# A change to a kernel

A Trainium2 kernel in Tile for eight cores. Each change is traced through the code before it is run; then its result is given, and at the end why.

## The inputs

From the reference program:

~~~python
D_MODEL = 1024
BATCH = 1
SEQ = 256
DEPTH = 1
HEAD_DIM = 64
N_HEADS_MOBA = 8
N_HEADS_RWKV = 8
W_MOBA = N_HEADS_MOBA * HEAD_DIM
W_RWKV = N_HEADS_RWKV * HEAD_DIM
MOBA_BLOCK = 256
MOBA_TOPK = 3
Q_CHUNK = 32
NUM_BUCKETS = 32
MAX_DISTANCE = 1024
D_FF = 2816
DECAY_LORA = 64
AAA_LORA = 64
GATE_LORA = 160
RMS_EPS = 1e-6
GN_EPS = HEAD_DIM * 1e-5
IN_COLS = 3 * W_MOBA + 3 * W_RWKV + 2 * D_MODEL
kernel_name = "hybrid_moba_rwkv7_macaron"
_drawn_inputs = setup_float32
def setup_float32(seed: int = 0) -> dict:
    key = jax.random.key(0)
    ks = iter(jax.random.split(key, 48))
    L, D = DEPTH, D_MODEL
    nrm = lambda shape, s: s * jax.random.normal(next(ks), shape, jnp.float32)
    uni = lambda shape, lo, hi: jax.random.uniform(next(ks), shape, jnp.float32, lo, hi)
    return {
        "x": jax.random.normal(next(ks), (BATCH, SEQ, D), jnp.float32),
        "rel_bias": nrm((NUM_BUCKETS, N_HEADS_MOBA), 0.1),
        "norm_ffn1": 1.0 + nrm((L, D), 0.05),
        "ffn1_gate": _dense(next(ks), (L, D, D_FF), D),
        "ffn1_up": _dense(next(ks), (L, D, D_FF), D),
        "ffn1_down": _dense(next(ks), (L, D_FF, D), D_FF),
        "norm_mix": 1.0 + nrm((L, D), 0.05),
        "w_in": _dense(next(ks), (L, D, IN_COLS), D),
        "mix_rkv": uni((L, 3, W_RWKV), 0.0, 1.0),
        "mix_wag": uni((L, 3, D), 0.0, 1.0),
        "w_lora_a": _dense(next(ks), (L, D, DECAY_LORA), D),
        "w_lora_b": _dense(next(ks), (L, DECAY_LORA, W_RWKV), DECAY_LORA, 0.1),
        "w0": uni((L, W_RWKV), -6.5, -1.5),
        "a_lora_a": _dense(next(ks), (L, D, AAA_LORA), D),
        "a_lora_b": _dense(next(ks), (L, AAA_LORA, W_RWKV), AAA_LORA, 0.1),
        "a0": nrm((L, W_RWKV), 0.1),
        "g_lora_a": _dense(next(ks), (L, D, GATE_LORA), D),
        "g_lora_b": _dense(next(ks), (L, GATE_LORA, W_RWKV), GATE_LORA),
        "k_k": 0.85 + nrm((L, W_RWKV), 0.05),
        "k_a": 1.0 + nrm((L, W_RWKV), 0.05),
        "r_k": nrm((L, N_HEADS_RWKV, HEAD_DIM), 0.1),
        "ln_x_w": 1.0 + nrm((L, W_RWKV), 0.05),
        "ln_x_b": nrm((L, W_RWKV), 0.02),
        "proj_a": _dense(next(ks), (L, W_MOBA, D), W_MOBA),
        "proj_b": _dense(next(ks), (L, W_RWKV, D), W_RWKV),
        "w_out": _dense(next(ks), (L, D, D), D),
        "norm_ffn2": 1.0 + nrm((L, D), 0.05),
        "ffn2_gate": _dense(next(ks), (L, D, D_FF), D),
        "ffn2_up": _dense(next(ks), (L, D, D_FF), D),
        "ffn2_down": _dense(next(ks), (L, D_FF, D), D_FF),
        "norm_final": 1.0 + nrm((D,), 0.05),
    }
def setup_float32(seed=0):
    import zlib
    import numpy as np
    out = dict(_drawn_inputs(seed))
    spreads = {}
    factors = {'rel_bias': 6.669,
     'w_lora_a': 8.0,
     'w_lora_b': 8.0,
     'a_lora_a': 4.762,
     'a_lora_b': 4.783,
     'a0': 4.563,
     'k_k': 5.559,
     'k_a': 3.994,
     'ln_x_w': 4.118,
     'ln_x_b': 8.0,
     'norm_ffn2': 2.935}
    for name, (base, spread) in spreads.items():
        noise = np.random.default_rng([zlib.crc32(name.encode()), seed]).standard_normal(out[name].shape)
        drawn = base * np.exp(spread * noise) if base else spread * noise
        out[name] = __import__('jax').numpy.asarray(drawn.astype(out[name].dtype))
    for name, factor in factors.items():
        out[name] = (out[name] * factor).astype(out[name].dtype)
    return out
def setup_inputs():
    return {k: jnp.asarray(v).astype(jnp.bfloat16) for k, v in setup_float32(0).items()}
~~~

## The kernel

This version passes the check below. Parts that the changes do not touch are left out, as marked.

~~~python
import math
import numpy as np
import ml_dtypes
import concourse.bass as bass
import concourse.tile as tile
from concourse import mybir
C8 = ("core_a", "core_b", "hbm")
def input_shard_spec():
    return {
        "rel_bias": (None, C8),
        "ffn1_gate": (None, None, C8),
        "ffn1_up": (None, None, C8),
        "ffn1_down": (None, None, C8),
        "ffn2_gate": (None, None, C8),
        "ffn2_up": (None, None, C8),
        "ffn2_down": (None, None, C8),
        "mix_rkv": (None, None, C8),
        "w_lora_a": (None, C8, None),
        "a_lora_a": (None, C8, None),
        "w_lora_b": (None, None, C8),
        "a_lora_b": (None, None, C8),
        "g_lora_b": (None, None, C8),
# ... lines 23 to 36 left out
BF = mybir.dt.bfloat16
F32 = mybir.dt.float32
OP = mybir.AluOpType
ACTF = mybir.ActivationFunctionType
KAP = 0.5 * math.exp(-0.5)
NEG = -1e30
def _bucket(d):
    if d < 16:
        return d
    starts = [16, 21, 27, 35, 46, 59, 77, 99, 128, 166, 216]
    b = 15
    for s in starts:
        if d >= s:
            b += 1
    return b
def _consts():
# ... lines 53 to 57 left out
    def add(name, m):
        nonlocal off
        full = np.zeros((128, m.shape[1]), np.float32)
        full[: m.shape[0]] = m
        cols[name] = (off, m.shape[1])
        off += m.shape[1]
        mats.append(full)
    add("eye", eye)
    add("two", 2.0 * eye)
    bd = eye.copy()
    bd[:64, :64] -= 1.0 / 64
    bd = bd[:, :64].copy()
    bd2 = np.zeros((128, 128), np.float32)
    bd2[:64, :64] = bd[:64]
# ... lines 72 to 75 left out
    blk[64:, 64:] = 1.0 / 64
    add("mean64", blk)
    bc = np.zeros((128, 2), np.float32)
    bc[:64, 0] = 1.0
# ... lines 80 to 94 left out
def kernel(tc, ins, outs):
    nc = tc.nc
    V, A, PE, SP, PL = nc.vector, nc.scalar, nc.tensor, nc.sync, nc.gpsimd
# ... lines 98 to 100 left out
    NC = carr.shape[1]
    CE = 256
    CM = cc_["lm4"][0]
    Wd = ins
    with tc.sbuf_pool(name="sb", bufs=1) as pool, tc.psum_pool(name="ps", bufs=1) as pp, \
            tc.tile_pool(name="dr", bufs=1, space=bass.MemoryType.DRAM) as dp, tc.manual_schedule():
        def sb(name, shape, dt=BF):
            return pool.tile(shape, dt, name=name)
        def ps(tag, name, shape, dt=F32):
            return pp.tile(shape, dt, tag=f"b{tag}", name=name)
        def mm(out, l, r, start, stop):
            PE.matmul(out, lhsT=l, rhs=r, start=start, stop=stop, skip_group_check=True)
        def lnexp():
            A.preload_act_table_set("natural_log_exp_and_others")
        MS = [(0, 128), (128, 128), (256, 96)]
        rA = [sb(f"rA{m}", [w, 8, 256]) for m, (o, w) in enumerate(MS)]
        rB = [sb(f"rB{m}", [w, 8, 256]) for m, (o, w) in enumerate(MS)]
        recv2t = sb("recv2", [128, 8, 288])
        recv2 = recv2t[:, :, 32:288]
        recg = sb("recg", [128, 8, 64])
        lwa = sb("lwa", [128, 8, 128])
# ... lines 122 to 128 left out
        HV = [slice(0, 128), slice(128, 256)]
        slots = {}
        for h in range(2):
            for m in range(3):
                slots["A", h, m] = rA[m][:, :, HV[h]]
                slots["B", h, m] = rB[m][:, :, HV[h]]
            slots["2", h] = recv2[:, :, HV[h]]
            slots["4", h] = recv4[:, :, HV[h]]
            slots["5", h] = recv5[:, :, HV[h]]
# ... lines 138 to 146 left out
        A.dma_start(out=cst[:, 0:CE], in_=cdram[:, 0:CE])
        SP.dma_start(out=row1[:], in_=Wd["norm_ffn1"][0, :].rearrange("(f p) -> f p", p=128))
        SP.dma_start(out=xt[:, 1, :], in_=Wd["x"][0, 128:256, :])
        lnexp()
        def cn(name, rows=128):
            o, w = cc_[name]
            return cst[0:rows, o:o + w]
# ... lines 154 to 159 left out
        def hcols(m):
            return bass.DynSlice(m, 128, step=2) if m < 2 else slice(256, 352)
        def load_down(tag, d, gate=None):
            v = d[0, :, :].rearrange("(r c) f -> c r f", r=8)
            t01 = sb(f"d{tag}01", [128, 8, 256])
            t2 = sb(f"d{tag}2", [96, 8, 128])
            if gate is not None:
                for t in (t01, t2):
                    V.tensor_copy(t[0:1, 0, 0:1], gate)
            SP.dma_start(out=t01[:], in_=d[0, :, :].rearrange("(r c) f -> r c f", r=8)[:, 0:256, :].rearrange("r (j m) f -> j r (m f)", m=2))
            SP.dma_start(out=t2[:], in_=v[256:352, :, :])
            return [t01[:, :, 0:128], t01[:, :, 128:256], t2[:]]
# ... lines 172 to 210 left out
        lb = sb("lb", [128, 64])
        w6 = sb("w6", [128, 8, 384])
        lgb1 = sb("lgb1", [128, 64])
        lgb2 = sb("lgb2", [32, 64])
# ... lines 215 to 221 left out
        def load_w6(i):
            SP.dma_start(out=w6[:, :, 64 * i:64 * i + 64], in_=win[:, :, bass.ds(pid * 64 + W6OFF[i], 64)])
        incs = {}
        def gather(key, src):
            incs[key] = cc.remote_dma_broadcast_einops(slots[key], src, remote_sem=cc.sems[names.index(key)], repeat="R p f -> S p R f")
        def wait(key):
            cc.wait_inc(cc.sems[names.index(key)], incs[key], acquire=[slots[key]])
        wcount = [0]
        def warm(bank, dep, n):
            wcount[0] += 1
            pw_ = ps(bank, f"warm{wcount[0]}", [128, 256])
            for _ in range(n):
                mm(pw_[0:128, :], dep[:, 0:128], dep, True, True)
        warm(3, zer[:], 8)
        psv = ps(2, "psv", [128, 16], BF)
        PE.transpose(psv[:, 0:8], row1[:], cn("eye")[0:8, 0:8])
        V1 = sb("V1", [128, 8], F32)
        junk = sb("junk", [128, 1024])
# ... lines 240 to 250 left out
        for i in range(2):
            for f4 in range(2):
                pt = ps(4 + 2 * i + f4, f"pt{i}{f4}", [128, 4, 128])
                for j in range(4):
                    f = 4 * f4 + j
                    PE.matmul(pt[:, j, :], lhsT=xt[:, i, 128 * f:128 * f + 128], rhs=cn("eye"), start=True, stop=True)
                if i == 1 and f4 == 1:
                    for t in range(2):
                        V.tensor_scalar(dg[:, t, :], cn("eye"), rs1[:, t:t + 1], None, OP.mult)
                V.tensor_tensor(hT[:, 4 * f4:4 * f4 + 4, 128 * i:128 * i + 128], pt[:], V1[:, 4 * f4:4 * f4 + 4].unsqueeze(2).to_broadcast([128, 4, 128]), OP.mult)
        rn1 = sb("rn1", [128, 256], F32)
        def ffn_bank(tag, h, m):
            return ps(3 * h + m, f"gu{tag}{h}{m}", [128, 2, 128])
        def ffn_mm(p, h, m, j, src, wgt, ks=range(8)):
            o, w = MS[m]
            for k in ks:
                mm(p[0:w, j, :], wgt[:, k, hcols(m)], src[:, k, HV[h]], j == 0 and k == 0, k == 7)
        def ffn_us(tag, h, m, p, rstd):
            o, w = MS[m]
            us = sb(f"us{tag}{h}{m}", [128, 2, 128])
            sv = sb(f"sv{tag}{h}{m}", [128, 128])
            V.tensor_tensor(us[0:w, :, :], p[0:w, :, :], rstd[0:w, HV[h]].unsqueeze(1).to_broadcast([w, 2, 128]), OP.mult)
            A.activation(sv[0:w, :], us[0:w, 0, :], ACTF.Silu)
            return tag, h, m, us, sv
        def ffn_hd(t):
            tag, h, m, us, sv = t
            o, w = MS[m]
            hd = sb(f"hid{tag}{h}{m}", [w, 128])
            V.tensor_tensor(hd[:], us[0:w, 1, :], sv[0:w, :], OP.mult)
            gather((tag, h, m), hd[:])
            return hd
        def down(tag, h, rr, dw, pd, start):
            for m in range(3):
                wait((tag, h, m))
                for r in range(8):
                    mm(pd[:], dw[m][:, r, :], rr[m][:, r, HV[h]], start and m == 0 and r == 0, m == 2 and r == 7)
        gu = {}
        for h in range(2):
            for m in range(3):
                gu[h, m] = ffn_bank("A", h, m)
        for ks in (range(4), range(4, 8)):
            for m in range(3):
                ffn_mm(gu[0, m], 0, m, 0, hT, g1w, ks)
        prx = ps(6, "prx", [128, 256])
        for i in range(2):
            PE.matmul(prx[:, 128 * i:128 * i + 128], lhsT=onesb[:], rhs=dg[:, i, :], start=True, stop=True)
        V.tensor_copy(rn1[:], prx[:])
        for m in range(2):
            ffn_mm(gu[1, m], 1, m, 0, hT, g1w)
        us = {}
        for m in range(2):
            ffn_mm(gu[0, m], 0, m, 1, hT, u1w, range(4))
        def up(h, m):
            ffn_mm(gu[h, m], h, m, 1, hT, u1w, range(4, 8) if h == 0 and m < 2 else range(8))
            us[h, m] = ffn_us("A", h, m, gu[h, m], rn1)
        up(0, 0)
        up(0, 1)
        ffn_hd(us[0, 0])
        up(0, 2)
        ffn_hd(us[0, 1])
        up(1, 0)
        ffn_hd(us[0, 2])
        up(1, 1)
        ffn_hd(us[1, 0])
        ffn_hd(us[1, 1])
        pv2 = ps(0, "pv2", [128, 32], BF)
        ffn_mm(gu[1, 2], 1, 2, 0, hT, g1w)
        up(1, 2)
        hd = ffn_hd(us[1, 2])
        PE.transpose(pv2[:, 0:27], rows[:], cn("eye")[0:27, 0:27])
        gather("L", lws[:])
        lnexp()
        VB = sb("VB", [128, 27], F32)
        V.tensor_copy(VB[:], pv2[:, 0:27])
        pss = ps(1, "pss", [128, 16])
        for h in range(2):
            PE.matmul(pss[64 * h:64 * h + 64, 0:10], lhsT=srow[:], rhs=cn("eye")[0:10, 0:10], start=True, stop=True)
        VS = sb("VS", [128, 16], F32)
        V.tensor_copy(VS[:, 0:10], pss[:, 0:10])
        rbw = sb("rbw", [33, 128])
        V.tensor_copy(rbw[:], rb[:].to_broadcast([33, 128]))
        px = [ps(6 + h, f"px1{h}", [128, 128]) for h in range(2)]
        for h in range(2):
            mm(px[h][:], xt[:, h, bass.ds(ppid * 128, 128)], cn("two"), True, False)
        pv = ps(2, "pv", [128, 384])
        m1b = sb("m1b", [128, 24])
        m2b = sb("m2b", [128, 24])
        m1 = sb("m1", [128, 24], F32)
        V.tensor_scalar(m1[:], VB[:, 3:27], -1.0, 1.0, OP.mult, OP.add)
        V.tensor_copy(m2b[:], VB[:, 3:27])
        V.tensor_copy(m1b[:], m1[:])
        lw2 = sb("lw2", [128, 8, 128])
        def fold_wa(eng, dst, mv, a, k0=0, k1=8):
            eng.tensor_tensor(dst[:, k0:k1, 64 * a:64 * a + 64], lwa[:, k0:k1, 64 * a:64 * a + 64], mv[:, 8 * a + k0:8 * a + k1].unsqueeze(2).to_broadcast([128, k1 - k0, 64]), OP.mult)
        VH = sb("VH", [128, 3], F32)
        V.tensor_scalar(VH[:, 2:3], VB[:, 1:2], 0.5, None, OP.mult)
        V.tensor_scalar(VS[:, 10:13], VS[:, 7:10], -1.0, 1.0, OP.mult, OP.add)
        V.tensor_scalar(VS[:, 13:14], VS[:, 3:4], 0.5, None, OP.mult)
        V.tensor_scalar(VS[:, 14:15], VS[:, 3:4], -0.5, 1.0, OP.mult, OP.add)
        V.tensor_scalar(VH[:, 0:2], VS[:, 0:2], 0.5, None, OP.mult)
        rk_b = sb("rk_b", [128, 64])
        V.tensor_copy(rk_b[:], VS[:, 6:7].to_broadcast([128, 64]))
        V.memset(recv2t[:, :, 0:32], 0.0)
        V.memset(rmt[:, 0:32], 0.0)
        V.memset(tgx[:], 0.0)
        gvec = sb("gvec", [128, 384])
        gdr = dp.tile([128, 384], BF, name="gdr")
        x1f = sb("x1f", [128, 256])
        x1g = sb("x1g", [128, 256])
        x1q = sb("x1q", [128, 256])
        x1fg = sb("x1fg", [128, 256], F32)
        def partial(sq, bank, key):
            pq = ps(bank, f"pq{key}", [128, 2])
            for j in range(2):
                PE.matmul(pq[:, j:j + 1], lhsT=sq[:, 128 * j:128 * j + 128], rhs=onecol[:], start=True, stop=True)
            sp_ = sb(f"sp{key}", [128, 2])
            V.tensor_copy(sp_[:], pq[:])
            gather(key, sp_[:])
        down("A", 0, rA, d1w, px[0], False)
        V.tensor_scalar(x1g[:, HV[0]], px[0][:], 0.5, VB[:, 0:1], OP.mult, OP.mult)
        gather(("2", 0), x1g[:, HV[0]])
        A.activation(x1q[:, HV[0]], px[0][:], ACTF.Square, scale=0.5)
        down("A", 1, rA, d1w, px[1], False)
        V.tensor_scalar(x1g[:, HV[1]], px[1][:], 0.5, VB[:, 0:1], OP.mult, OP.mult)
        gather(("2", 1), x1g[:, HV[1]])
        A.activation(x1q[:, HV[1]], px[1][:], ACTF.Square, scale=0.5)
        wait("L")
        V.tensor_copy(w6[0:1, 0, :].rearrange("p (s c) -> p s c", c=64)[:, :, 0], x1g[0:1, 128:134])
        fold_wa(V, lw2, m2b, 0, 0, 4)
        partial(x1q, 5, "s2")
        V.tensor_copy(cst[0:1, CE:CE + 1], x1g[0:1, 0:1])
        fold_wa(V, lw2, m2b, 0, 4, 8)
        fold_wa(V, lw2, m2b, 1)
        PE.matmul(pv[:], lhsT=rbw[:], rhs=ohs[:], start=True, stop=True)
        for h in range(2):
            A.activation(x1f[:, HV[h]], px[h][:], ACTF.Copy, scale=0.5)
        A.dma_start(out=lb[0:64, :], in_=Wd["w_lora_b"][0, :, :])
        A.dma_start(out=lb[64:128, :], in_=Wd["a_lora_b"][0, :, :])
        A.copy(gvec[:], pv[:])
        load_w6(0)
        load_w6(1)
        for i in (2, 3, 4):
            load_w6(i)
        SP.dma_start(out=cst[:, CE:CM], in_=cdram[:, CE:CM])
        load_w6(5)
        lpid = PL.partition_id()
        wait(("2", 0))
        HS = [slice(0, 64), slice(64, 128)]
        CS = [slice(0, 128), slice(128, 256)]
        def mm8(out, w, src, start=True, stop=True, ks=range(8)):
            for k in ks:
                mm(out, w[:, k, :], src[:, k, :], start and k == 0, stop and k == 7)
        pwa = [ps(0, "pwa0", [128, 256]), ps(1, "pwa1", [128, 256])]
        def pwa_mm(h, i):
            w_ = (lwa, lw2)[i]
            for k in range(8):
                mm(pwa[i][:, HV[h]], w_[:, k, :], recv2[:, k, HV[h]], h == 0 and k == 0, h == 1 and k == 7)
        def rstd_bc(tag, s_, bank):
            l_ = sb(f"ls{tag}", [128, 2], F32)
            r_ = sb(f"rc{tag}", [128, 2], F32)
            A.activation(l_[:], s_[:], ACTF.Ln, scale=1.0 / 1024, bias=eps[:, 0:1])
            A.activation(r_[:], l_[:], ACTF.Exp, scale=-0.5)
            dd = sb(f"dd{tag}", [128, 2, 128])
            pr = ps(bank, f"pr{tag}", [128, 256])
            for j in range(2):
                V.tensor_scalar(dd[:, j, :], cn("eye"), r_[:, j:j + 1], None, OP.mult)
                PE.matmul(pr[:, 128 * j:128 * j + 128], lhsT=onesb[:], rhs=dd[:, j, :], start=True, stop=True)
            return pr, r_
# ... lines 419 to 426 left out
        G = sb("G", [128, 256])
# ... lines 428 to 445 left out
        V.memset(rmc[0:64, 0:1], 1.0)
        A.copy(rm, prm[:])
        A.copy(rmc[64:128, :], prm[64:128, 127:256])
        A.copy(rmc[0:64, 1:129], prm[0:64, 0:128])
        A.preload_act_table_set("exp_and_others")
        def split_start(bank, name, n):
            p = ps(bank, name, [128, n, 129])
            mm(p[:, :, 0], zer[:, 0:128], zer[:, 0:n], True, False)
            return p
        def split_proj(p, i, c0, src):
            for k in range(8):
                mm(p[0:64, i, 1:129], w6[:, k, c0:c0 + 64], src[:, k, 0:128], False, k == 7)
                mm(p[64:128, i, 0:129], w6[:, k, c0:c0 + 64], src[:, k, 127:256], False, k == 7)
        pk = split_start(2, "pk", 1)
        split_proj(pk, 0, 0, recv2)
        prv = split_start(3, "prv", 2)
        split_proj(prv, 0, 64, recv2)
        pka = ps(4, "pka", [128, 256])
        kav = sb("kav", [128, 256])
        pq_ = ps(2, "pqa", [64, 256])
        qa = sb("qa", [64, 256])
        wa1 = sb("wa1", [128, 256])
        wa2 = sb("wa2", [128, 257])
        V.memset(wa2[:, 0:1], 0.0)
        cx = sb("cx", [128, 129], F32)
        V.memset(cx[:, 0:1], -128.0)
        V.tensor_tensor(wa1[:], pwa[0][:], rm[:], OP.mult)
        V.tensor_tensor(wa2[:, 1:257], pwa[1][:], rm[:], OP.mult)
        V.tensor_tensor(wa1[:], wa1[:], wa2[:, 1:257], OP.subtract)
        hwa = sb("hwa", [128, 256])
        V.tensor_tensor(hwa[:], wa1[:], wa2[:, 0:256], OP.add)
        A.activation(hwa[0:64, :], hwa[0:64, :], ACTF.Tanh)
        pzw = ps(5, "pzw", [128, 128])
        pza = ps(7, "pza", [128, 128])
        for c in range(2):
            PE.matmul(pza[64 * c:64 * c + 64, :], lhsT=lb[64:128, :], rhs=hwa[64:128, 128 * c:128 * c + 128], start=True, stop=True)
        for c in range(2):
            PE.matmul(pzw[64 * c:64 * c + 64, :], lhsT=lb[0:64, :], rhs=hwa[0:64, 128 * c:128 * c + 128], start=True, stop=True)
        split_proj(prv, 1, 128, recv2)
        tk = sb("tk", [128, 129])
        uk = sb("uk", [128, 129])
        kmix = sb("kmix", [128, 128])
        thw = sb("thw", [128, 128], F32)
        tha = sb("tha", [128, 128])
        V.tensor_tensor(tk[:], pk[:, 0, :], rmc[:], OP.mult)
        trv = sb("trv", [128, 2, 129])
        V.tensor_scalar(uk[:], tk[:], VS[:, 8:9], None, OP.mult)
        A.activation(thw[:], pzw[:], ACTF.Tanh, scale=0.5, bias=VH[:, 0:1])
        A.activation(tha[:], pza[:], ACTF.Tanh, scale=0.5, bias=VH[:, 1:2])
        V.scalar_tensor_tensor(kmix[:], tk[:, 1:129], VS[:, 11:12], uk[:, 0:128], OP.mult, OP.add)
        kkr = sb("kkr", [128, 128])
        V.tensor_scalar(kkr[:], kmix[:], VS[:, 2:3], None, OP.mult)
        V.tensor_tensor_scan(cx[:, 1:129], thw[:], ones[:], -128.0, OP.add, OP.add)
        E = sb("E", [128, 129])
        Ef = sb("Ef", [128, 1], F32)
        Ei = sb("Ei", [128, 128])
        kk2 = sb("kk2", [128, 128])
        A.activation(kk2[:], kkr[:], ACTF.Square)
        A.activation(E[:], cx[:], ACTF.Exp, scale=-KAP)
        A.activation(Ei[:], cx[:, 1:129], ACTF.Exp, scale=KAP)
        pn = ps(0, "pn", [128, 2])
        PE.matmul(pn[:], lhsT=kk2[:], rhs=cn("bcol"), start=True, stop=True)
        mm8(pka[:], w6[:, :, 192:320], recv2, ks=range(0, 3))
        nmx = sb("nmx", [128, 2], F32)
        nn = sb("nn", [128, 2], F32)
        aa = sb("aa", [128, 128])
        V.tensor_scalar(aa[:], tha[:], 0.5, 0.5, OP.mult, OP.add)
        kka = sb("kka", [128, 128])
        V.tensor_tensor(kka[:], kkr[:], aa[:], OP.mult)
        ar = sb("ar", [128, 2, 128])
        V.scalar_tensor_tensor(ar[:, 0, :], kkr[:], -1.0, E[:, 0:128], OP.mult, OP.mult)
        bt = sb("bt", [128, 128])
        V.tensor_scalar(nmx[:], pn[:], 1e-24, None, OP.max)
        V.tensor_tensor(bt[:], kka[:], Ei[:], OP.mult)
        V.reciprocal(nn[:], nmx[:])
        V.tensor_tensor(trv[:], prv[:], rmc[:].unsqueeze(1).to_broadcast([128, 2, 129]), OP.mult)
        hm = sb("hm", [128, 8, 33])
        xg = sb("xg", [128, 8, 32])
        own = bass.ds(lpid * 32 + 31, 33)
        PL.tensor_tensor(hm[:], recv2t[:, :, own], rmt[:, own].unsqueeze(1).to_broadcast([128, 8, 33]), OP.mult)
        PL.tensor_tensor(xg[:], hm[:, :, 0:32], hm[:, :, 1:33], OP.subtract)
        PL.tensor_tensor(xg[:], xg[:], m2b[:, 16:24].unsqueeze(2).to_broadcast([128, 8, 32]), OP.mult)
        PL.tensor_tensor(xg[:], xg[:], hm[:, :, 1:33], OP.add)
        f1 = sb("f1", [128, 128])
        kp = sb("kp", [128, 128])
        kt = sb("kt", [128, 128])
        PL.tensor_scalar(f1[:], tha[:], VS[:, 13:14], VS[:, 14:15], OP.mult, OP.add)
        PL.tensor_tensor(kp[:], kmix[:], f1[:], OP.mult)
        PL.tensor_tensor(kt[:], kp[:], Ei[:], OP.mult)
        Bm = [sb(f"Bm{c}", [128, 256]) for c in range(2)]
        T = [sb(f"T{c}", [128, 2, 128]) for c in range(2)]
        Xs = [sb(f"Xs{c}", [128, 128]) for c in range(2)]
        tm = [sb(f"tm{c}", [128, 128]) for c in range(2)]
        pbs = [ps(6 + c, f"pb{c}", [128, 128]) for c in range(2)]
        for c in range(2):
            PE.matmul(pbs[c][:], lhsT=bt[HS[c], :], rhs=ar[HS[c], 0, :], start=True, stop=True)
        mm8(pka[:], w6[:, :, 192:320], recv2, ks=range(3, 8))
        pTs = [ps(c, f"pT{c}", [128, 2, 128]) for c in range(2)]
        for c in range(2):
            for j in range(2):
                mm(pTs[c][:, j, :], cn("eye"), cn("eye"), j == 0, False)
        urv = sb("urv", [128, 2, 129])
        rce = sb("rce", [128, 2], F32)
        A.activation(urv[:, 0, :], trv[:, 0, :], ACTF.Copy, scale=VS[:, 7:8])
        for c in range(2):
            V.scalar_tensor_tensor(tm[c][:], pbs[c][:], nn[:, c:c + 1], cn("um1"), OP.mult, OP.mult)
        for c in range(2):
            V.scalar_tensor_tensor(Bm[c][:, 0:128], pbs[c][:], nn[:, c:c + 1], cn("us"), OP.mult, OP.mult)
        for c in range(2):
            mm(pTs[c][:, 0, :], tm[c][:], cn("eye"), False, True)
            mm(pTs[c][:, 1, :], cn("eye"), tm[c][:], False, True)
            A.copy(T[c][:], pTs[c][:])
        A.activation(urv[:, 1, :], trv[:, 1, :], ACTF.Copy, scale=VS[:, 9:10])
        A.copy(kav[64:128, :], pka[64:128, :])
        mm8(pq_[:], w6[:, :, 320:384], recv2, ks=range(0, 2))
        rmix = sb("rmix", [128, 128])
        V.scalar_tensor_tensor(rmix[:], trv[:, 0, 1:129], VS[:, 10:11], urv[:, 0, 0:128], OP.mult, OP.add)
        V.tensor_tensor(ar[:, 1, :], rmix[:], E[:, 1:129], OP.mult)
        def level(m, fd=(), fm=(), fe=()):
            pX = [ps(6 + c, f"pX{m}{c}", [128, 128]) for c in range(2)]
            pY = [ps(c, f"pY{m}{c}", [128, 2, 128]) for c in range(2)]
            for c in range(2):
                PE.matmul(pX[c][:], lhsT=Bm[c][:, 0:128], rhs=T[c][:, 0, :], start=True, stop=True)
                V.tensor_tensor(Xs[c][:], pX[c][:], cn(f"lm{m}"), OP.mult)
            for c in range(2):
                if m < 64:
                    mm(pY[c][:], cn("eye"), T[c][:], True, False)
                else:
                    mm(pY[c][:, 1, :], cn("eye"), T[c][:, 1, :], True, False)
            for f in fd:
                f()
            for c in range(2):
                if m < 64:
                    mm(pY[c][:, 0, :], T[c][:, 1, :], Xs[c][:], False, True)
                mm(pY[c][:, 1, :], Xs[c][:], T[c][:, 1, :], False, True)
                if m < 64:
                    A.copy(T[c][:], pY[c][:])
                else:
                    A.copy(T[c][:, 1, :], pY[c][:, 1, :])
                for f in (fm if c == 0 else fe):
                    f()
        bh = sb("bh", [128, 2, 128])
        DC = math.exp(-128.0 * KAP)
        def d_bh():
            V.tensor_scalar(Ef[:], E[:, 128:129], DC, None, OP.mult)
            V.tensor_scalar(bh[64:128, 0, :], bt[0:64, :], Ef[0:64, :], None, OP.mult)
            V.tensor_scalar(bh[64:128, 1, :], kt[0:64, :], Ef[0:64, :], None, OP.mult)
            PL.tensor_tensor(rkp[:], rmix[:], kp[:], OP.mult)
        vmix = sb("vmix", [128, 128])
        rkp = sb("rkp", [128, 128])
        VC = sb("VC", [128, 2, 64])
        VA = sb("VA", [128, 2, 64])
        Km = [sb(f"Km{c}", [128, 256]) for c in range(2)]
        usui = cst[:, cc_["us"][0]:cc_["us"][0] + 256]
        Pn = sb("Pn", [128, 2, 256])
        mx = sb("mx", [128, 2], F32)
        sm = sb("sm", [128, 2], F32)
        rc = sb("rc", [128, 2], F32)
        Ls = [sb(f"L{i}", [128, 128 * (i + 1)], F32) for i in range(2)]
        Pe = [sb(f"Pe{i}", [128, 128 * (i + 1)]) for i in range(2)]
        PT = sb("PT", [128, 3, 128])
        Ya = sb("Ya", [128, 128])
        XB = sb("XB", [128, 256])
        XK = sb("XK", [128, 256])
        W = sb("W", [128, 4, 64])
        sgx = sb("sgx", [128, 64])
        tab = sb("tab", [128, 2, 256], F32)
        bank = {}
        bulk_list = []
        def mk_gab():
            pgab = bank["pgab"] = ps(2, "pgab", [128, 2, 256])
            for j in range(2):
                for k in range(8):
                    bulk_list.append((pgab[:, j, :], wgab[:, k, 128 * j:128 * j + 128], recv2[:, k, :], j == 0 and k == 0, k == 7))
        def bulk(n):
            for _ in range(min(n, len(bulk_list))):
                mm(*bulk_list.pop(0))
        def d_ka():
            V.tensor_tensor(kav[0:64, :], pka[0:64, :], rm[0:64, :], OP.mult)
            V.tensor_scalar(rce[:], rcm[:], 0.125, None, OP.mult)
        def d_uv():
            PL.tensor_scalar(vmix[:], trv[:, 1, 1:129], VS[:, 12:13], None, OP.mult)
            PL.tensor_tensor(vmix[:], vmix[:], urv[:, 1, 0:128], OP.add)
        def p_km():
            bank["km"] = [ps(5, "pkm0", [128, 256]), ps(3, "pkm1", [128, 256])]
            for c in range(2):
                PE.matmul(bank["km"][c][:], lhsT=kt[HS[c], :], rhs=ar[HS[c], :, :], start=True, stop=True)
        def d_km(c):
            V.tensor_tensor(Km[c][:], bank["km"][c][:], usui, OP.mult)
        def p_s():
            pS = bank["pS"] = ps(4, "pS", [128, 2, 256])
            for i in range(2):
                n = 128 * (i + 1)
                PE.matmul(pS[:, i, 0:n], lhsT=qa[:, CS[i]], rhs=kav[0:64, 0:n], start=True, stop=True)
        def d_s(i):
            pS = bank["pS"]
            n = 128 * (i + 1)
            g0 = 128 if i == 0 else 0
            V.scalar_tensor_tensor(Ls[i][:], pS[:, i, 0:n], rce[:, i:i + 1], G[:, g0:g0 + n], OP.mult, OP.add)
        def d_mx(i):
            V.tensor_reduce(mx[:, i:i + 1], Ls[i][:], mybir.AxisListType.X, OP.max, negate=True)
        def p_v():
            pvc = bank["pvc"] = ps(5, "pvc", [128, 2, 2, 64])
            PE.matmul(pvc[:, 0, :, :], lhsT=vmix[:], rhs=cn("cent"), start=True, stop=True)
            for c in range(2):
                PE.matmul(pvc[:, 1, c, :], lhsT=kav[64:128, CS[c]], rhs=cn("eye")[64:128, 64:128], start=True, stop=True)
        def a_v():
            A.copy(VC[:], bank["pvc"][:, 0, :, :])
        def a_va():
            for c in range(2):
                A.activation(VA[:, c, :], bank["pvc"][:, 1, c, :], ACTF.Copy, scale=rcm[:, c:c + 1])
        def a_sm(i):
            A.activation(Pe[i][:], Ls[i][:], ACTF.Exp, bias=mx[:, i:i + 1], accum_out=sm[:, i:i + 1])
        def d_sm(i):
            n = 128 * (i + 1)
            V.reciprocal(rc[:, i:i + 1], sm[:, i:i + 1])
            V.tensor_scalar(Pn[:, i, 0:n], Pe[i][:], rc[:, i:i + 1], None, OP.mult)
        def p_x():
            pxb = ps(3, "pxb", [128, 2, 256])
            PE.matmul(pxb[:, 0, :], lhsT=bh[64:128, 0, :], rhs=ar[64:128, :, :], start=True, stop=True)
            PE.matmul(pxb[:, 1, :], lhsT=bh[64:128, 1, :], rhs=ar[64:128, :, :], start=True, stop=True)
            bank["pxb"] = pxb
        def a_xb():
            A.activation(XB[:], bank["pxb"][:, 0, :], ACTF.Copy, scale=nn[:, 0:1])
        def a_xk():
            A.copy(XK[:], bank["pxb"][:, 1, :])
        def p_w0():
            pw0 = bank["pw0"] = ps(3, "pw0", [128, 64])
            PE.matmul(pw0[:, 0:64], lhsT=Km[0][:, 0:128], rhs=VC[:, 0, :], start=True, stop=True)
        def p_qb():
            pw0 = bank["pw0b"] = ps(3, "pw0b", [128, 128])
            PE.matmul(pw0[:], lhsT=bt[HS[0], :], rhs=ar[HS[0], 1, :], start=True, stop=True)
            pw1 = bank["pw1"] = ps(5, "pw1", [128, 128])
            PE.matmul(pw1[:], lhsT=bt[HS[1], :], rhs=ar[HS[1], 1, :], start=True, stop=True)
        def d_w0():
            V.tensor_copy(W[:, 0, :], bank["pw0"][:, 0:64])
        def d_qb(c):
            V.scalar_tensor_tensor(Bm[c][:, 128:256], bank["pw0b"][:] if c == 0 else bank["pw1"][:], nn[:, c:c + 1], cn("ui"), OP.mult, OP.mult)
        def p_t():
            psT = ps(4, "psT", [128, 3, 128], BF)
            nb = 0
            for i in range(2):
                for j in range(i + 1):
                    PE.transpose(psT[:, nb, :], Pn[:, i, CS[j]], cn("eye"))
                    nb += 1
            bank["psT"] = psT
        def a_t():
            A.copy(PT[:], bank["psT"][:])
        def p_ya():
            pya = ps(4, "pya", [128, 128])
            PE.matmul(pya[0:64, :], lhsT=VA[:, 0, :], rhs=PT[:, 0, :], start=True, stop=True)
            PE.matmul(pya[64:128, :], lhsT=VA[:, 0, :], rhs=PT[:, 1, :], start=True, stop=False)
            PE.matmul(pya[64:128, :], lhsT=VA[:, 1, :], rhs=PT[:, 2, :], start=False, stop=True)
            bank["pya"] = pya
        def a_ya():
            V.tensor_copy(Ya[:], bank["pya"][:])
            gather("8", Ya[:])
        def u2_gate(h, src):
            V.tensor_copy(u2w[0:1, 4 * h, 0:1], src[0:1, 0:1])
            SP.dma_start(out=u2w[:, 4 * h:4 * h + 4, :], in_=Wd["ffn2_up"][0, :, :].rearrange("(k p) c -> p k c", p=128)[:, 4 * h:4 * h + 4, :])
        def a_tab():
            for j in range(2):
                V.tensor_tensor(tab[:, j, :], bank["pgab"][:, j, :], rm[:], OP.mult)
                A.activation(tab[:, j, :], tab[:, j, :], ACTF.Tanh, scale=0.5)
        def p_gl():
            pgx = bank["pgx"] = ps(5, "pgx", [128, 64])
            for k in range(8):
                mm(pgx[:, 0:32], lg[:, k, 0:128], xg[:, k, :], k == 0, False)
        def p_gl2():
            pgx = bank["pgx"]
            for k in range(8):
                mm(pgx[0:32, 32:64], lg[:, k, 128:160], xg[:, k, :], False, k == 7)
        def a_gl():
            pgx = bank["pgx"]
            A.activation(tgx[:, 0:32], pgx[:, 0:32], ACTF.Tanh, scale=0.5)
            A.activation(tgx[0:32, 32:64], pgx[0:32, 32:64], ACTF.Tanh, scale=0.5)
            V.tensor_scalar(sgx[:], tgx[:], 0.5, 0.5, OP.mult, OP.add)
            gather("g", sgx[:])
        def p_bn():
            pbn = bank["pbn"] = [ps(3 + 2 * c, f"pbn{c}", [128, 128]) for c in range(2)]
            for c in range(2):
                PE.matmul(pbn[c][HS[c], :], lhsT=rk_b[HS[c], :], rhs=rkp[HS[c], :], start=True, stop=True)
        B = lambda n: (lambda: bulk(n))
        L = lambda f, *a: (lambda: f(*a))
        pqm = lambda a, b: L(mm8, pq_[:], w6[:, :, 320:384], recv2, True, True, range(a, b))
        level(2, (p_km,), (), (pqm(2, 5), d_ka, L(d_km, 0), d_uv))
        mk_gab()
        level(4, (pqm(5, 8), L(A.copy, qa[:], pq_[:])), (), (p_gl, p_s, L(d_km, 1), d_bh, L(d_s, 0)))
        level(8, (p_gl2,), (), (p_x, L(d_s, 1), L(d_mx, 0), L(d_mx, 1), a_gl, a_xb, a_xk))
        level(16, (p_v, ), (), (B(2), L(a_sm, 0), L(a_sm, 1)))
        level(32, (B(2), ), (), (B(3), L(d_sm, 0), L(d_sm, 1), a_v, a_va))
        level(64, (p_w0, p_t, d_w0), (), (B(2), a_t,))
        pwo = ps(6, "pwo", [128, 64])
        PE.matmul(pwo[:], lhsT=T[0][:, 1, :], rhs=W[:, 0, :], start=True, stop=True)
        V.tensor_copy(W[:, 1, :], pwo[:])
        lnexp()
        p_qb()
        d_qb(0)
        pwb = ps(7, "pwb", [128, 64])
        PE.matmul(pwb[:], lhsT=Km[1][:, 0:128], rhs=VC[:, 1, :], start=True, stop=False)
        PE.matmul(pwb[:], lhsT=XK[:, 0:128], rhs=VC[:, 0, :], start=False, stop=False)
        PE.matmul(pwb[:], lhsT=XB[:, 0:128], rhs=W[:, 1, :], start=False, stop=True)
        V.tensor_copy(W[:, 2, :], pwb[:])
        d_qb(1)
        p_ya()
        wait("g")
        pgg = ps(1, "pgg", [128, 128])
        def p_gg(c):
            pv_ = pgg[HS[c], :].rearrange("p (r t) -> p r t", r=4)
            PE.matmul(pv_, lhsT=lgb2[:], rhs=recg[0:32, 4 * c:4 * c + 4, 32:64], start=True, stop=False)
            PE.matmul(pv_, lhsT=lgb1[:], rhs=recg[:, 4 * c:4 * c + 4, 0:32], start=False, stop=True)
        p_gg(0)
        a_ya()
        pwc = ps(6, "pwc", [128, 64])
        PE.matmul(pwc[:], lhsT=T[1][:, 1, :], rhs=W[:, 2, :], start=True, stop=True)
        V.tensor_copy(W[:, 3, :], pwc[:])
        u2_gate(0, Ya)
        p_gg(1)
        p_bn()
        py = ps(0, "py", [128, 128])
        PE.matmul(py[0:64, :], lhsT=VC[:, 0, :], rhs=Km[0][:, 128:256], start=True, stop=False)
        PE.matmul(py[0:64, :], lhsT=W[:, 1, :], rhs=Bm[0][:, 128:256], start=False, stop=True)
        PE.matmul(py[64:128, :], lhsT=VC[:, 1, :], rhs=Km[1][:, 128:256], start=True, stop=False)
        PE.matmul(py[64:128, :], lhsT=VC[:, 0, :], rhs=XK[:, 128:256], start=False, stop=False)
        PE.matmul(py[64:128, :], lhsT=W[:, 1, :], rhs=XB[:, 128:256], start=False, stop=False)
        PE.matmul(py[64:128, :], lhsT=W[:, 3, :], rhs=Bm[1][:, 128:256], start=False, stop=True)
        ysq = sb("ysq", [128, 128])
        A.activation(ysq[:], py[:], ACTF.Square)
        pvr = ps(7, "pvr", [128, 128])
        PE.matmul(pvr[:], lhsT=cn("mean64"), rhs=ysq[:], start=True, stop=True)
        bulk(16)
        gbv = sb("gbv", [128, 128], F32)
        gw = sb("gw", [128, 128], F32)
        for c in range(2):
            V.tensor_tensor(gbv[HS[c], :], bank["pbn"][c][HS[c], :], vmix[HS[c], :], OP.mult)
        V.tensor_scalar(gw[:], pgg[:], VS[:, 4:5], None, OP.mult)
        V.scalar_tensor_tensor(gbv[:], gbv[:], VS[:, 5:6], pgg[:], OP.add, OP.mult)
        yg = sb("yg", [128, 128], F32)
        V.tensor_tensor(yg[:], py[:], gw[:], OP.mult)
        lv = sb("lv", [128, 128], F32)
        rv = sb("rv", [128, 128], F32)
        A.activation(lv[:], pvr[:], ACTF.Ln, bias=eps[:, 1:2])
        A.activation(rv[:], lv[:], ACTF.Exp, scale=-0.5)
        V.tensor_tensor(yg[:], yg[:], rv[:], OP.mult)
        Yb = sb("Yb", [128, 128])
        V.tensor_tensor(Yb[:], yg[:], gbv[:], OP.add)
        gather("3", Yb[:])
        V.tensor_copy(u2w[0:1, 4, 0:1], Yb[0:1, 0:1])
        SP.dma_start(out=u2w[:, 4:8, :], in_=Wd["ffn2_up"][0, :, :].rearrange("(k p) c -> p k c", p=128)[:, 4:8, :])
        A.preload_act_table_set("exp_and_others")
        bulk(16)
        wait("8")
        def proj(banks, name, w, src):
            o = [ps(banks[c], f"{name}{c}", [128, 128]) for c in range(2)]
            for c in range(2):
                for r in range(8):
                    PE.matmul(o[c][:], lhsT=w[HS[c], r, :], rhs=src[HS[c], r, :], start=(r == 0), stop=(r == 7))
            return o
        a_tab()
        lnexp()
        pma = proj((3, 4), "pma", pa2, recv8)
        mA = sb("mA", [128, 256], F32)
        for c in range(2):
            V.scalar_tensor_tensor(mA[:, CS[c]], tab[:, 0, CS[c]], 1.0, pma[c][:], OP.add, OP.mult)
        warm(1, recv2[:, 0, :], 4)
        wait("3")
        pmb = proj((5, 7), "pmb", pb2, recv3)
        mB = sb("mB", [128, 256], F32)
        mg = sb("mg", [128, 256])
        for c in range(2):
            V.scalar_tensor_tensor(mB[:, CS[c]], tab[:, 1, CS[c]], 1.0, pmb[c][:], OP.add, OP.mult)
            V.tensor_tensor(mg[:, CS[c]], mA[:, CS[c]], mB[:, CS[c]], OP.add)
            gather(("4", c), mg[:, CS[c]])
        po = [ps(h, f"po{h}", [128, 128]) for h in range(2)]
        for h in range(2):
            mm(po[h][:], cn("two"), x1f[:, HV[h]], True, False)
        warm(2, recv2[:, 0, :], 11)
        dgf = sb("dgf", [128, 128])
        V.tensor_scalar(dgf[:], cn("eye"), VB[:, 2:3], None, OP.mult)
        pnf = ps(3, "pnf", [128, 128])
        mm(pnf[:], onesb[:], dgf[:], True, True)
        nfb = sb("nfb", [128, 128], F32)
        V.tensor_scalar(nfb[:], pnf[:], 0.5, None, OP.mult)
        x2f = sb("x2f", [128, 256])
        x2g = sb("x2g", [128, 256])
        x2q = sb("x2q", [128, 256])
        for h in range(2):
            wait(("4", h))
            for k in range(8):
                mm(po[h][:], wo[:, k, :], recv4[:, k, HV[h]], False, k == 7)
            V.tensor_scalar(x2g[:, HV[h]], po[h][:], VH[:, 2:3], None, OP.mult)
            gather(("5", h), x2g[:, HV[h]])
            A.activation(x2q[:, HV[h]], po[h][:], ACTF.Square, scale=0.5)
            A.activation(x2f[:, HV[h]], po[h][:], ACTF.Copy, scale=0.5)
        warm(6, recv2[:, 0, :], 3)
        partial(x2q, 7, "s5")
        d2w = load_down("2", Wd["ffn2_down"], x2g[0:1, 128:129])
        warm(6, recv2[:, 0, :], 2)
        rn = sb("rn", [128, 256], F32)
        gu = {}
# ... lines 846 to 879 left out
        for h in range(2):
            mm(px3[h][:], x2f[:, HV[h]], cn("two"), True, False)
        for h in range(2):
            for m in range(3):
# ... lines 884 to 900 left out
~~~

## The check

Each version is built for the chip and then run in the instruction-level simulator with its race detector on. The run must end, and the outputs must be finite and agree with the reference within bounds. A version can fail by a data race, a semaphore race, a deadlock, NaN or inf, wrong values, a read of memory that it has not written, or a refusal by the build. The simulator fills memory that was never written with NaN and refuses most reads of bytes that still belong to an earlier tile. Tile gives a tile its slot at its first write; tiles of one tag take their slots in the order in which the code first writes them, while other ready work may be reordered; a deadlock over slots is found when the kernel is built.

## Change 1, to the kernel above

~~~diff
--- before.py
+++ after.py
@@ -348,8 +348,7 @@
         V.tensor_scalar(VS[:, 13:14], VS[:, 3:4], 0.5, None, OP.mult)
         V.tensor_scalar(VS[:, 14:15], VS[:, 3:4], -0.5, 1.0, OP.mult, OP.add)
         V.tensor_scalar(VH[:, 0:2], VS[:, 0:2], 0.5, None, OP.mult)
-        rk_b = sb("rk_b", [128, 64])
-        V.tensor_copy(rk_b[:], VS[:, 6:7].to_broadcast([128, 64]))
+        rk_b = sb("rk_b", [128, 128])
         V.memset(recv2t[:, :, 0:32], 0.0)
         V.memset(rmt[:, 0:32], 0.0)
         V.memset(tgx[:], 0.0)
@@ -503,9 +502,10 @@
         A.activation(kk2[:], kkr[:], ACTF.Square)
         A.activation(E[:], cx[:], ACTF.Exp, scale=-KAP)
         A.activation(Ei[:], cx[:, 1:129], ACTF.Exp, scale=KAP)
+        mm8(pka[:], w6[:, :, 192:320], recv2, ks=range(0, 3))
         pn = ps(0, "pn", [128, 2])
         PE.matmul(pn[:], lhsT=kk2[:], rhs=cn("bcol"), start=True, stop=True)
-        mm8(pka[:], w6[:, :, 192:320], recv2, ks=range(0, 3))
+        mm8(pka[:], w6[:, :, 192:320], recv2, ks=range(3, 7))
         nmx = sb("nmx", [128, 2], F32)
         nn = sb("nn", [128, 2], F32)
         aa = sb("aa", [128, 128])
@@ -539,11 +539,11 @@
         pbs = [ps(6 + c, f"pb{c}", [128, 128]) for c in range(2)]
         for c in range(2):
             PE.matmul(pbs[c][:], lhsT=bt[HS[c], :], rhs=ar[HS[c], 0, :], start=True, stop=True)
-        mm8(pka[:], w6[:, :, 192:320], recv2, ks=range(3, 8))
         pTs = [ps(c, f"pT{c}", [128, 2, 128]) for c in range(2)]
         for c in range(2):
             for j in range(2):
                 mm(pTs[c][:, j, :], cn("eye"), cn("eye"), j == 0, False)
+        mm8(pka[:], w6[:, :, 192:320], recv2, ks=range(7, 8))
         urv = sb("urv", [128, 2, 129])
         rce = sb("rce", [128, 2], F32)
         A.activation(urv[:, 0, :], trv[:, 0, :], ACTF.Copy, scale=VS[:, 7:8])
@@ -557,7 +557,7 @@
             A.copy(T[c][:], pTs[c][:])
         A.activation(urv[:, 1, :], trv[:, 1, :], ACTF.Copy, scale=VS[:, 9:10])
         A.copy(kav[64:128, :], pka[64:128, :])
-        mm8(pq_[:], w6[:, :, 320:384], recv2, ks=range(0, 2))
+        mm8(pq_[:], w6[:, :, 320:384], recv2, ks=range(0, 3))
         rmix = sb("rmix", [128, 128])
         V.scalar_tensor_tensor(rmix[:], trv[:, 0, 1:129], VS[:, 10:11], urv[:, 0, 0:128], OP.mult, OP.add)
         V.tensor_tensor(ar[:, 1, :], rmix[:], E[:, 1:129], OP.mult)
@@ -622,6 +622,7 @@
                 mm(*bulk_list.pop(0))
         def d_ka():
             V.tensor_tensor(kav[0:64, :], pka[0:64, :], rm[0:64, :], OP.mult)
+            V.tensor_scalar(rk_b[:], cn("mean64"), VS[:, 6:7], 64.0, OP.mult, OP.mult)
             V.tensor_scalar(rce[:], rcm[:], 0.125, None, OP.mult)
         def d_uv():
             PL.tensor_scalar(vmix[:], trv[:, 1, 1:129], VS[:, 12:13], None, OP.mult)
@@ -721,23 +722,26 @@
             A.activation(tgx[0:32, 32:64], pgx[0:32, 32:64], ACTF.Tanh, scale=0.5)
             V.tensor_scalar(sgx[:], tgx[:], 0.5, 0.5, OP.mult, OP.add)
             gather("g", sgx[:])
+        gbv = sb("gbv", [128, 128], F32)
         def p_bn():
-            pbn = bank["pbn"] = [ps(3 + 2 * c, f"pbn{c}", [128, 128]) for c in range(2)]
-            for c in range(2):
-                PE.matmul(pbn[c][HS[c], :], lhsT=rk_b[HS[c], :], rhs=rkp[HS[c], :], start=True, stop=True)
+            pbn = bank["pbn"] = ps(4, "pbn", [128, 128])
+            PE.matmul(pbn[:], lhsT=rk_b[:], rhs=rkp[:], start=True, stop=True)
+        def d_bn():
+            V.tensor_tensor(gbv[:], bank["pbn"][:], vmix[:], OP.mult)
         B = lambda n: (lambda: bulk(n))
         L = lambda f, *a: (lambda: f(*a))
         pqm = lambda a, b: L(mm8, pq_[:], w6[:, :, 320:384], recv2, True, True, range(a, b))
-        level(2, (p_km,), (), (pqm(2, 5), d_ka, L(d_km, 0), d_uv))
+        level(2, (), (), (p_km, pqm(3, 5), d_ka, d_bh, d_uv))
         mk_gab()
-        level(4, (pqm(5, 8), L(A.copy, qa[:], pq_[:])), (), (p_gl, p_s, L(d_km, 1), d_bh, L(d_s, 0)))
-        level(8, (p_gl2,), (), (p_x, L(d_s, 1), L(d_mx, 0), L(d_mx, 1), a_gl, a_xb, a_xk))
-        level(16, (p_v, ), (), (B(2), L(a_sm, 0), L(a_sm, 1)))
-        level(32, (B(2), ), (), (B(3), L(d_sm, 0), L(d_sm, 1), a_v, a_va))
-        level(64, (p_w0, p_t, d_w0), (), (B(2), a_t,))
+        level(4, (), (), (pqm(5, 8), p_gl, L(A.copy, qa[:], pq_[:]), L(d_km, 0), L(d_km, 1)))
+        level(8, (), (), (p_s, p_gl2, L(d_s, 0), a_gl))
+        level(16, (), (), (p_x, p_v, L(d_s, 1), L(d_mx, 0), L(d_mx, 1), a_xb, a_xk, a_v))
+        level(32, (), (), (p_bn, p_w0, B(2), d_w0, L(a_sm, 0), L(a_sm, 1)))
+        level(64, (d_bn,), (), (B(2), L(d_sm, 0), L(d_sm, 1), a_va, p_t))
         pwo = ps(6, "pwo", [128, 64])
         PE.matmul(pwo[:], lhsT=T[0][:, 1, :], rhs=W[:, 0, :], start=True, stop=True)
         V.tensor_copy(W[:, 1, :], pwo[:])
+        a_t()
         lnexp()
         p_qb()
         d_qb(0)
@@ -760,8 +764,6 @@
         PE.matmul(pwc[:], lhsT=T[1][:, 1, :], rhs=W[:, 2, :], start=True, stop=True)
         V.tensor_copy(W[:, 3, :], pwc[:])
         u2_gate(0, Ya)
-        p_gg(1)
-        p_bn()
         py = ps(0, "py", [128, 128])
         PE.matmul(py[0:64, :], lhsT=VC[:, 0, :], rhs=Km[0][:, 128:256], start=True, stop=False)
         PE.matmul(py[0:64, :], lhsT=W[:, 1, :], rhs=Bm[0][:, 128:256], start=False, stop=True)
@@ -769,15 +771,13 @@
         PE.matmul(py[64:128, :], lhsT=VC[:, 0, :], rhs=XK[:, 128:256], start=False, stop=False)
         PE.matmul(py[64:128, :], lhsT=W[:, 1, :], rhs=XB[:, 128:256], start=False, stop=False)
         PE.matmul(py[64:128, :], lhsT=W[:, 3, :], rhs=Bm[1][:, 128:256], start=False, stop=True)
+        p_gg(1)
         ysq = sb("ysq", [128, 128])
         A.activation(ysq[:], py[:], ACTF.Square)
         pvr = ps(7, "pvr", [128, 128])
         PE.matmul(pvr[:], lhsT=cn("mean64"), rhs=ysq[:], start=True, stop=True)
         bulk(16)
-        gbv = sb("gbv", [128, 128], F32)
         gw = sb("gw", [128, 128], F32)
-        for c in range(2):
-            V.tensor_tensor(gbv[HS[c], :], bank["pbn"][c][HS[c], :], vmix[HS[c], :], OP.mult)
         V.tensor_scalar(gw[:], pgg[:], VS[:, 4:5], None, OP.mult)
         V.scalar_tensor_tensor(gbv[:], gbv[:], VS[:, 5:6], pgg[:], OP.add, OP.mult)
         yg = sb("yg", [128, 128], F32)
~~~

### Trace

1. Hunks in order.
   - Setup: `rk_b` grows from [128, 64] to [128, 128], and its early fill is removed.
   - pka (tag b4): k is split 0..2, 3..6, 7 around `pn` (b0), `pbs` (b6, b7) and `pTs` (b0, b1).
   - pq_ (b2): the first group becomes k 0..2.
   - `d_ka`: fills `rk_b` from `cn("mean64")`.
   - `gbv` is allocated earlier, `p_bn` becomes one [128, 128] tile on b4, and `d_bn` is new.
   - The level tables are rearranged over b2 to b5; `a_t()` moves after `W[:, 1, :]`.
   - `p_gg(1)` moves behind the py matmuls; the old gbv loop goes.

2. Is every k of pka and pq_ summed once? For pka, `range(0, 3)`, `range(3, 7)` and `range(7, 8)` give 0..7. `start and k == 0` fires once and `stop and k == 7` once. The k = 7 matmul precedes `A.copy(kav[64:128, :], pka[64:128, :])` and `d_ka`. For pq_, `range(0, 3)`, `pqm(3, 5)` and `pqm(5, 8)` give 0..7, and `L(A.copy, qa[:], pq_[:])` follows the last. No other group starts in b4 or b2 between. `pgab` is named by `mk_gab()` before that copy, but its first write is the first `B(2)`, now in level 32. Both sums are complete.

3. Is the new `rk_b` the same operand? The printed line `blk[64:, 64:] = 1.0 / 64` and the name show the lower block; the rest of blk is partly left out (_consts). Its use in `pvr`, as a per-head mean, needs a block diagonal of 1/64. Row q becomes VS[q, 6] over its own head's 64 columns and 0 elsewhere, since 64 · 1/64 = 1 exactly. So `PE.matmul(pbn[:], lhsT=rk_b[:], rhs=rkp[:]...)` gives, at output p, the sum over q in p's head. That equals the two removed 64-row matmuls. The vector instruction takes one fp32 pointer scalar and one immediate, the form `V.tensor_scalar(x1g..., 0.5, VB[:, 0:1], ...)` mixes too. The write is in level 2 and the read in level 32. The cst load for those columns is a write that Tile tracks against the read.

4. Does the moved `d_bh` read anything unwritten? It now runs in level 2's fe. It reads `E` (Exp above), `bt`, `kt` (PL above), `rmix` (just before `def level`) and `kp`. It writes `rkp`, whose `sb` line executes before the level calls, so the closure resolves. `bh` is next read by `p_x` in level 16. `rkp` is read by `p_bn` in level 32 and `vmix` by `d_bn` in level 64. All have writers before them.

5. Tags through the levels; fe runs once, after c = 1.
   - Level 2: `p_km` writes pkm0 on b5 and pkm1 on b3. Before them were pzw (read by the thw Tanh) and prv (read into trv). Clear.
   - Level 4: `pqm(5, 8)`, `p_gl`, qa copy, `d_km(0)`, `d_km(1)`. `p_gl` first writes pgx on b5, while pkm0 is still to be read by `d_km(0)`, later in the code. Left open for step 6.
   - Level 8: `p_s` writes pS on b4; pka's last reader is `d_ka`, level 2. `p_gl2` extends pgx with start False, after `p_gl` started the bank; `a_gl` reads it. `p_gl2` reaches partitions 0:32, columns 32:64, whose bits that start cleared.
   - Level 16: `p_x` takes b3 after `d_km(1)`; `p_v` takes b5 after `a_gl`; `d_s(1)` is pS's last read.
   - Level 32: `p_bn` takes b4 after `d_s(1)`; `p_w0` takes b3 after `a_xb` and `a_xk`, reading VC from `a_v` in level 16.
   - Level 64: `d_bn` in fd reads pbn before `p_t` takes b4 in fe. `a_va` reads pvc before `p_qb` takes b5, and `d_w0` precedes `p_qb`'s b3.
   - After: `a_t()` reads psT before `p_ya` takes b4.
   One place remains.

6. Does b5 in level 4 lock up? pgx cannot have the slot until pkm0 is released, and that release depends on every accessor, `d_km(0)` included. What does `d_km(0)` need? `V.tensor_tensor(Km[c][:], bank["km"][c][:], usui, OP.mult)` needs the pkm0 matmul (level 2, earlier on PE) and the constants. On VectorE its predecessors are Xs for both c of level 4, and `d_ka` and `d_bh` of level 2. Their PE producers (pX of level 4, pka k = 7) all stand before `p_gl`. `d_bh` also needs kt from PL, which depends on nothing in `p_gl`. ScalarE's T copies for level 4 precede fe, and the qa copy needs only pqm(5, 8), also before `p_gl`. No predecessor of `d_km(0)` lies behind `p_gl` on any queue. PE stands at `p_gl` until VectorE finishes one multiply, then goes on. Tag order pkm0, pgx, pvc is also the first-write order. Tile lets ready work on other engines go ahead, so the slot frees. The code is under `tc.manual_schedule()`; if that held one global order across engines, the build would report a slot deadlock here. No printed line shows such a global order.

7. Is the data in b5 safe? pgx's write is ordered behind pkm0's release, so `d_km(0)` reads pkm0's own values. Km[0] is first used by `p_w0` in level 32 and Km[1] by pwb later. The same slot wait stood before, with `d_km(0)` in level 2, ahead of `p_gl`.

8. The softmax chain: `d_s(0)` in level 8, `d_s(1)` and both `d_mx` in 16, `a_sm` in 32, `d_sm` in 64, followed by `p_t` in the same fe. `rce` is set in `d_ka`. `a_sm` uses Exp and `a_gl` Tanh, both before `lnexp()`; `a_t` is only a copy. Each producer precedes its consumer.

9. Does `p_gg(1)` disturb pgg? Its halves sit on partitions 0..63 and 64..127 of b1. The Trainium skill's PSUM page says a first matmul clears bits per bank and written 32-partition quadrant, so the second half's start leaves the first half's bits alone. The first reader of pgg is `gw`, after both halves. py on b0 is written after level 64's pY0 was copied; the removal of the b3 and b5 pbn tiles leaves pma and pmb with older predecessors only. Nothing is disturbed.

10. `gbv` is now fully written by `d_bn`: all 128 partitions, one PSUM input and one SBUF input, which VectorE allows. The later `scalar_tensor_tensor` reads it in place. The growth of `rk_b` is 128 bytes per partition.

11. Weighing: the arithmetic, operands and first writes all close. The riskiest new access is `p_gl` taking b5 ahead of `d_km(0)` in the code; it closes because `d_km(0)` depends only on work ahead of `p_gl`. The forecast is a pass, with a slot deadlock at build as the one alternative of weight.

Verdict before the run: it passes the check (chance of passing: 64 in 100).

### Result

The version passed the check.

## Why change 1 passed

A near version deadlocked:

~~~text
concourse.bass_interp.DeadlockException: Deadlock detected!
Tile pw0_940 (needed by I-941, InstMatmult from kernel.py::676) is waiting for a slot of tag 'b3' of pool 'ps' (bufs=1); all of that tag's slots are held by pbn0_922.
If the tiles on a line above must be live at the same time, raise bufs= for their tag or give some of them another tag.
Core 0, ins I-944, InstMatmult from kernel.py::112 deadlocked waiting for instruction I-941, InstMatmult from kernel.py::676 to start in instruction I-944
Core 0, ins I-945, InstTensorCopy from kernel.py::586 deadlocked waiting for instruction I-944, InstMatmult from kernel.py::112 to complete in instruction I-945
[cut]
~~~

From that version to this one (the hunks that bear on the fault; 5 others are left out):

~~~diff
--- before.py
+++ after.py
@@ -726,20 +725,18 @@
         gbv = sb("gbv", [128, 128], F32)
         def p_bn():
-            pbn = bank["pbn"] = [ps(3 + c, f"pbn{c}", [128, 128]) for c in range(2)]
-            for c in range(2):
-                PE.matmul(pbn[c][HS[c], :], lhsT=rk_b[HS[c], :], rhs=rkp[HS[c], :], start=True, stop=True)
+            pbn = bank["pbn"] = ps(4, "pbn", [128, 128])
+            PE.matmul(pbn[:], lhsT=rk_b[:], rhs=rkp[:], start=True, stop=True)
         def d_bn():
-            for c in range(2):
-                V.tensor_tensor(gbv[HS[c], :], bank["pbn"][c][HS[c], :], vmix[HS[c], :], OP.mult)
+            V.tensor_tensor(gbv[:], bank["pbn"][:], vmix[:], OP.mult)
         B = lambda n: (lambda: bulk(n))
         L = lambda f, *a: (lambda: f(*a))
         pqm = lambda a, b: L(mm8, pq_[:], w6[:, :, 320:384], recv2, True, True, range(a, b))
-        level(2, (p_km,), (), (pqm(3, 6), d_ka, L(d_km, 0), d_uv))
+        level(2, (), (), (p_km, pqm(3, 5), d_ka, d_bh, d_uv))
         mk_gab()
-        level(4, (), (), (pqm(6, 8), L(A.copy, qa[:], pq_[:]), L(d_km, 1), d_bh))
-        level(8, (), (), (p_s, p_gl, p_gl2, L(d_s, 0), L(d_s, 1)))
-        level(16, (p_x,), (), (p_v, L(d_mx, 0), L(d_mx, 1), a_gl, a_xb, a_xk))
-        level(32, (), (), (p_bn, B(1), L(a_sm, 0), L(a_sm, 1), a_v))
-        level(64, (p_w0, L(d_sm, 0)), (), (B(2), d_w0, L(d_sm, 1), p_t, a_va, d_bn))
+        level(4, (), (), (pqm(5, 8), p_gl, L(A.copy, qa[:], pq_[:]), L(d_km, 0), L(d_km, 1)))
+        level(8, (), (), (p_s, p_gl2, L(d_s, 0), a_gl))
+        level(16, (), (), (p_x, p_v, L(d_s, 1), L(d_mx, 0), L(d_mx, 1), a_xb, a_xk, a_v))
+        level(32, (), (), (p_bn, p_w0, B(2), d_w0, L(a_sm, 0), L(a_sm, 1)))
+        level(64, (d_bn,), (), (B(2), L(d_sm, 0), L(d_sm, 1), a_va, p_t))
         pwo = ps(6, "pwo", [128, 64])
         PE.matmul(pwo[:], lhsT=T[0][:, 1, :], rhs=W[:, 0, :], start=True, stop=True)
~~~

The easiest place to break is the PSUM slot of `pbn`. With one buffer per tag, a tile keeps its bank until its last reader, and each engine's queue is in order. So, where `tc.manual_schedule()` fixes each engine's order as here, the reader must not be queued behind work that needs the slot. The single buffer per tag stands in the code and in the message; that VectorE's queue is strictly first in, first out is stated on the Trainium skill's PSUM page.

In the near version `p_bn`, in `level(32, ...)`, put pbn0 on b3 and pbn1 on b4. `p_w0`, in `level(64, ...)`, then needed b3, but pbn0's reader `d_bn` stood last in that level, behind `d_w0`. `d_w0` copies the tile that `p_w0` writes. So `p_w0` waited for `d_bn`, `d_bn` queued behind `d_w0`, and `d_w0` waited for `p_w0`. The message names the slot: pw0_940 waits for b3, held by pbn0_922. The message as printed does not show the links through `d_w0`; they follow from the near version's `level(64, ...)` line and the code of `d_w0`.

Here `ps(4, "pbn", [128, 128])` leaves b3 to `p_w0`, whose previous tile pxb is read by `a_xb` and `a_xk` in level 16. `level(64, (d_bn,), ...)` puts the reader before `p_t`, b4's next user. Of TensorE's work, what precedes `d_bn` on VectorE needs only matmuls issued earlier. In the older passing kernel `p_bn` came after `d_w0` and both `d_qb` calls.

On a chip. No chip run of this version is shown, and a pass in the simulator leaves that open.

The trace in hindsight. The forecast was right. Step 5 decided it: b3 goes from pxb to pw0 after `a_xb` and `a_xk`, and "`d_bn` in fd reads pbn before `p_t` takes b4" is the order the near version lacked. One label in step 3 is false: the two 64-partition halves are not two heads but the two 128-token chunks of the core's one head, as `split_proj` and the `pzw` matmuls show. The block-diagonal algebra is the same, so the conclusion of step 3 stands. Step 11 named `p_gl` on b5 as the riskiest access; the near version's failure instead lay on b3, which step 5 had closed. The run settles step 6's open doubt about `tc.manual_schedule()`: `p_gl` written before `d_km(0)` did not lock up in the build or the simulator. Step 3 rested partly on `_consts`, whose upper half of `blk` is left out; the pass agrees with a block-diagonal `mean64`.

To carry over. When a schedule table moves a PSUM producer earlier under one-buffer tags and `tc.manual_schedule()`, follow each bank to its next user and check that the old tile's last reader is not queued behind an instruction that waits for that next user.
